# A change to a kernel

A Trainium2 kernel in raw Bass. Each change is traced through the code before it is run; then its result is given, and at the end why.

## The inputs

From the reference program:

~~~python
D_MODEL = 1024
BATCH = 1
SEQ = 512
DEPTH = 2
DEC_BATCH = 8
DEC_SEQ = 16
PAST_LEN = 1024
CHUNK = 64
Q_BLOCK = 128
N_A_LAYERS = max(1, DEPTH // 2)
N_B_LAYERS = DEPTH - N_A_LAYERS
DH_A = 64
H_A = D_MODEL // (2 * DH_A)
DV_A = 2 * DH_A
H_B = 16
DH_B = D_MODEL // H_B
D_FF = ((8 * D_MODEL + 3 * 256 - 1) // (3 * 256)) * 256
ROPE_THETA = 10000.0
EPS = 1e-6
kernel_name = 'yoco_diffattn_stickbreaking_stream_step'
_drawn_inputs = setup_inputs
def setup_inputs(seed: int = 0) -> dict:
    key = jax.random.key(seed)
    ks = jax.random.split(key, 20)
    def nrm(k, shape, scale=1.0):
        return jax.random.normal(k, shape, jnp.float32) * scale
    qkv_cols = 2 * H_A * 2 * DH_A + H_A * DV_A
    return {
        'x_prompt': nrm(ks[0], (BATCH, SEQ, D_MODEL)),
        'x_sample': nrm(ks[1], (DEC_BATCH, DEC_SEQ, D_MODEL)),
        'cache_k_a': nrm(ks[2], (N_A_LAYERS, DEC_BATCH, PAST_LEN, H_A, 2, DH_A)),
        'cache_v_a': nrm(ks[3], (N_A_LAYERS, DEC_BATCH, PAST_LEN, H_A, DV_A)),
        'cache_k_s': nrm(ks[4], (DEC_BATCH, PAST_LEN, H_B, DH_B)),
        'cache_v_s': nrm(ks[5], (DEC_BATCH, PAST_LEN, H_B, DH_B)),
        'norm_mix_g': 1.0 + nrm(ks[6], (DEPTH, D_MODEL), 0.02),
        'norm_ffn_g': 1.0 + nrm(ks[7], (DEPTH, D_MODEL), 0.02),
        'w_qkv_a': nrm(ks[8], (N_A_LAYERS, D_MODEL, qkv_cols), D_MODEL ** -0.5),
        'q_norm_g_a': 1.0 + nrm(ks[9], (N_A_LAYERS, DH_A), 0.02),
        'k_norm_g_a': 1.0 + nrm(ks[10], (N_A_LAYERS, DH_A), 0.02),
        'lambda_a': nrm(ks[11], (N_A_LAYERS, 4, DH_A), 0.1),
        'subln_g_a': 1.0 + nrm(ks[12], (N_A_LAYERS, DV_A), 0.02),
        'w_o_a': nrm(ks[13], (N_A_LAYERS, H_A * DV_A, D_MODEL), (H_A * DV_A) ** -0.5),
        'kv_norm_g': 1.0 + nrm(ks[14], (D_MODEL,), 0.02),
        'w_kv_s': nrm(ks[15], (D_MODEL, 2 * H_B * DH_B), D_MODEL ** -0.5),
        'w_q_b': nrm(ks[16], (N_B_LAYERS, D_MODEL, H_B * DH_B), D_MODEL ** -0.5),
        'w_o_b': nrm(ks[17], (N_B_LAYERS, H_B * DH_B, D_MODEL), (H_B * DH_B) ** -0.5),
        'w_gate_up': nrm(ks[18], (DEPTH, D_MODEL, 2 * D_FF), D_MODEL ** -0.5),
        'w_down': nrm(ks[19], (DEPTH, D_FF, D_MODEL), D_FF ** -0.5),
    }
def setup_inputs(seed=0):
    import zlib
    import numpy as np
    out = dict(_drawn_inputs(seed))
    spreads = {}
    factors = {'norm_ffn_g': 3.348,
     'q_norm_g_a': 3.154,
     'subln_g_a': 4.008,
     'kv_norm_g': 8.28,
     'cache_k_s': 4.686}
    for name, (base, spread) in spreads.items():
        noise = np.random.default_rng([zlib.crc32(name.encode()), seed]).standard_normal(out[name].shape)
        drawn = base * np.exp(spread * noise) if base else spread * noise
        out[name] = __import__('jax').numpy.asarray(drawn.astype(out[name].dtype))
    for name, factor in factors.items():
        out[name] = (out[name] * factor).astype(out[name].dtype)
    return out
~~~

## The kernel

This version passes the check below. Parts that the changes do not touch are left out, as marked.

~~~python
from contextlib import ExitStack, contextmanager
import numpy as np
import concourse.bass as bass
from concourse import mybir
F32 = mybir.dt.float32
F32R = mybir.dt.float32r
ALU = mybir.AluOpType
ACT = mybir.ActivationFunctionType
AX = mybir.AxisListType
P = 128
D = 1024
KT = D // P
SEQ, DEC_B, DEC_T, PAST = 512, 8, 16, 1024
TOK = SEQ + DEC_B * DEC_T
TT = TOK // P
HALF = TOK // 2
DH = 64
D_FF = ((8 * D + 3 * 256 - 1) // (3 * 256)) * 256
UC = 256
QB = SEQ // P
# ... lines 21 to 24 left out
SCALE = DH ** -0.5
# ... lines 26 to 28 left out
C_ID, C_MA, C_MB, C_MS, C_SEL, C_A, C_B, C_COS, C_SIN, C_N = np.cumsum(
# ... lines 30 to 32 left out
class Chain:
    def __init__(self, eng, sem):
        self.eng, self.sem, self.n, self.at = eng, sem, 0, None
    def value(self):
        return self.n if self.at is None else self.at + self.n
    def link(self, ins):
        ins.then_inc(self.sem, 1)
        self.n += 1
        self.eng.wait_ge(self.sem, self.value())
    @contextmanager
    def loop(self, count, steps):
        start = self.n
        with self.eng.Fori(0, count) as i:
            self.at = i * steps if steps else None
            yield i
            assert self.n == start + steps, (self.n - start, steps)
            self.at = None
        self.n = start + count * steps
def program(nc, a_x, a_w, a_ka, a_va, a_ks, a_vs, a_const, a_small, o_y, o_ka, o_va, o_ks, o_vs):
    with ExitStack() as ctx:
        def sem(name):
            return ctx.enter_context(nc.semaphore(name))
        def sb(stack, name, shape, dt=F32):
            return stack.enter_context(nc.sbuf_tensor(name, shape, dt))
        xT = sb(ctx, "xT", [P, KT, TOK])
        work = sb(ctx, "work", [P, KT, TOK])
        qks = sb(ctx, "qks", [P, 2 * KT, P])
        w_raw = sb(ctx, "w_raw", [P, 2, KT, UC])
        w_hi = [sb(ctx, f"w_hi{s}", [P, KT, UC], F32R) for s in range(2)]
        w_lo = [sb(ctx, f"w_lo{s}", [P, KT, UC], F32R) for s in range(2)]
# ... lines 63 to 66 left out
        st = sb(ctx, "st", [P, 96])
        rope_c = sb(ctx, "rope_c", [P, 2, TT, DH])
        rope_s = sb(ctx, "rope_s", [P, 2, TT, DH])
        rows = sb(ctx, "rows", [P, 2, TOK])
        ident = const[:, C_ID:C_ID + P]
        lam = st[:, 0:1]
        neg_lam = st[:, 1:2]
        coef = st[:, 2:3]
        gsub = st[:, 3:4]
        with ExitStack() as s:
            h_hi = sb(s, "h_hi", [P, KT, TOK], F32R)
            h_lo = sb(s, "h_lo", [P, KT, TOK], F32R)
# ... lines 79 to 93 stand in the diff
            kbuf = [sb(s, f"kbuf{g}", [P, 4, PAST]) for g in range(G)]
            vbuf = [sb(s, f"vbuf{g}", [P, KT, 512]) for g in range(G)]
            sp = [sb(s, f"sp{g}", [P, KEYS]) for g in range(G)]
            sw = sb(s, "sw", [P, KEYS])
            swt = [sb(s, f"swt{g}", [P, KT, P]) for g in range(G)]
            swn = [sb(s, f"swn{g}", [DEC_T, P]) for g in range(G)]
            qs = sb(s, "qs", [P, G, 640])
            osb = sb(s, "osb", [32, D])
            vnew = sb(s, "vnew", [DEC_T, G, 512])
            sel_r = [sb(s, f"sel_r{g}", [P, 64]) for g in range(G)]
        with ExitStack() as s:
# ... lines 105 to 109 left out
        ps = ctx.enter_context(nc.psum_tensor("ps", [P, 8, 512], F32))
        def sems(prefix, names):
            return {n: sem(f"{prefix}_{n}") for n in names.split()}
        loaded = sems("in", "const small x raw0 raw1")
        hi_done, lo_done = sem("w_hi_done"), sem("w_lo_done")
        mm = sem("mm")
        act_steps, dve_steps = sem("act_steps"), sem("dve_steps")
        setup = sems("setup", "const lam_in lam_exp done")
        qk = sems("qk", "ev sq ms rstd rot tr tev stored vstored")
        stored = sem("stored")
        settled = sem("settled")
        order = [("qkv", 12, TT), ("oa", 4, 2), ("ff0", sum(CHUNKS) + 4 * len(CHUNKS), 2), ("ks", 4, 2),
# ... lines 122 to 130 left out
        def split_hi(act, ph, j, s):
# ... lines 132 to 137 left out
            nc.scalar.activation(w_hi[s][:, :, :], w_raw[:, s, :, :], ACT.Copy).then_inc(hi_done, 1)
        def split_lo(dve, ph, j, s):
# ... lines 140 to 143 left out
            nc.vector.tensor_tensor(w_lo[s][:, :, :], w_raw[:, s, :, :], w_hi[s][:, :, :].bitcast(F32),
                                    ALU.subtract).then_inc(lo_done, 1)
        def settle(eng):
            eng.sem_inc(settled, 1)
        def mm3(out, s_hi, s_lo, m_hi, m_lo, first, last):
            nc.tensor.matmul(out, s_hi, m_hi, start=first, stop=False, skip_group_check=True)
            nc.tensor.matmul(out, s_hi, m_lo, start=False, stop=False, skip_group_check=True)
            return nc.tensor.matmul(out, s_lo, m_hi, start=False, stop=last, skip_group_check=True)
        class Norm:
            def __init__(self, name, gain, again=False):
                self.gain, self.again = gain, again
                self.s = sems(name, "hi lo" if again else "sq sum ms mean std rstd y hi lo")
# ... lines 156 to 158 left out
            def act(self, act, x_ready, h_free):
                s = self.s
                if not self.again:
                    act.wait_ge(*x_ready)
                    nc.scalar.activation(work[:, :, :], xT[:, :, :], ACT.Square).then_inc(s["sq"], 1)
                    act.wait_ge(s["mean"], 1)
                    nc.scalar.activation(rows[:, 1, :], rows[:, 1, :], ACT.Sqrt).then_inc(s["std"], 1)
                    act.wait_ge(s["y"], 1)
                act.wait_ge(*h_free)
                for t in range(KT):
                    nc.scalar.activation(h_hi[:, t, :], work[:, t, :], ACT.Copy, scale=self.g(t))\
                        .then_inc(s["hi"], 1)
            def dve(self, dve):
                s = self.s
                if not self.again:
                    dve.wait_ge(s["sq"], 1)
                    nc.vector.tensor_reduce(rows[:, 0, :], work[:, :, :].rearrange("p k n -> p n k"),
                                            AX.X, ALU.add).then_inc(s["sum"], 1)
# ... lines 177 to 181 left out
                    nc.vector.reciprocal(rows[:, 0, :], rows[:, 1, :]).then_inc(s["rstd"], 1)
                    dve.wait_ge(s["rstd"], 1)
                    nc.vector.tensor_tensor(work[:, :, :], xT[:, :, :],
                                            rows[:, 0, :].unsqueeze(1).broadcast_to([P, KT, TOK]),
                                            ALU.mult).then_inc(s["y"], 1)
                for t in range(KT):
                    dve.wait_ge(s["hi"], t + 1)
                    nc.vector.scalar_tensor_tensor(h_lo[:, t, :], work[:, t, :], self.g(t),
                                                   h_hi[:, t, :].bitcast(F32), ALU.mult, ALU.subtract)\
                        .then_inc(s["lo"], 1)
            def pe(self, pe):
                if not self.again:
                    pe.wait_ge(self.s["sum"], 1)
                    for h in range(2):
                        last = nc.tensor.matmul(ps[:, h, 0:HALF], ones[:, :],
                                                rows[:, 0, h * HALF:(h + 1) * HALF], start=True, stop=True)
                    last.then_inc(self.s["ms"], 1)
        def token_unit(pe, ph, j, s, ev, ev0, h_ready=None):
# ... lines 200 to 202 left out
            for t in range(TT):
                if ev0 is not None:
                    pe.wait_ge(ev, j * TT + (ev0 + t - TT + 1))
                for k in range(KT):
                    last = mm3(ps[:, t, 0:UC], h_hi[:, k, t * P:(t + 1) * P], h_lo[:, k, t * P:(t + 1) * P],
# ... lines 208 to 219 left out
        def qk_transposes(pe, j):
# ... lines 221 to 223 left out
            for n in range(2):
                for t in range(TT):
                    out = ps[:, 5 + n, t * P:(t + 1) * P] if t < QB else ps[:, 7, n * P:(n + 1) * P]
                    last = nc.tensor.transpose(out, rot[:, t, n * P:(n + 1) * P], ident)
# ... lines 228 to 243 left out
        def qk_dve(dve, ch, j, s, which):
# ... lines 245 to 252 left out
            if not (isinstance(j, int) and j == 0):
                dve.wait_ge(qk["tr"], j)
            if which == 1:
                dve.wait_ge(qk["stored"], (j - 4) * 16) if not (isinstance(j, int) and j == 4) else None
# ... lines 257 to 264 left out
            nc.vector.tensor_tensor(rot, rot, swp, ALU.add).then_inc(qk["rot"], 1)
        def feature_unit(pe, ph, j, s, m_hi, m_lo, kts, bank0, frees, ready=(), ready_last=()):
# ... lines 267 to 269 left out
            for n in range(2):
                if frees[n] is not None:
                    pe.wait_ge(*frees[n])
                for k in range(kts):
# ... lines 274 to 276 left out
                    for i, (w, m) in enumerate(((w_hi[s], m_hi), (w_hi[s], m_lo), (w_lo[s], m_hi))):
                        for h in range(2):
                            last = nc.tensor.matmul(
# ... lines 280 to 282 left out
                last.then_inc(mm, 1)
        def banks(b):
            return ps[:, b:b + 2, 0:HALF]
        def in_pairs(eng, n, step, chain=None, links=0):
# ... lines 287 to 297 left out
        def residual_pe(pe, ph, j0, x0, m_hi, m_lo, kts, ready=(), ready_last=()):
            def step(j, s):
                first = isinstance(j, int) and j == 0
                frees = [(x_done, j * 2 + (x0 + n - 1)) if not (first and x0 == 0) else None for n in range(2)]
                feature_unit(pe, ph, j + j0, s, m_hi, m_lo, kts, 4, frees,
                             ready if first else (), ready_last if first else ())
# ... lines 304 to 306 left out
        def residual_dve(dve, ph, j0):
            def step(j, s):
                split_lo(dve, ph, j + (j0 + 1), 1 - s)
                for n in range(2):
                    dve.wait_ge(mm, tiles_before(ph, j + j0) + (n + 1))
                    x = xT[:, bass.ds(j * 2 + n, 1), :].rearrange("p a (h c) -> p (a h) c", h=2)
                    nc.vector.tensor_tensor(x, banks(4 + 2 * n), x, ALU.add).then_inc(x_done, 1)
            in_pairs(dve, 4, step)
        ff = sems("ff", "gate up hi lo")
        def ffn_pe(pe, ph, f0, x0, h_ready):
            j0 = 0
            for c, n in enumerate(CHUNKS):
                def step(j, s):
                    first = isinstance(j, int) and j == 0 and f0 == 0
                    frees = [None, None] if first else [(ff["gate"], j + f0), (ff["up"], j + f0)]
                    ready = h_ready if isinstance(j, int) and j == 0 and c == 0 else ()
                    feature_unit(pe, ph, j + j0, s, h_hi, h_lo, KT, 0, frees, ready)
                in_pairs(pe, n, step)
                j0, f0 = j0 + n, f0 + n
                residual_pe(pe, ph, j0, x0, gu_hi, gu_lo, n, [(ff["lo"], f0 - 1)], [(ff["lo"], f0)])
                j0, x0 = j0 + 4, x0 + KT
        def ffn_act(act, ph, f0):
            j0 = 0
            for n in CHUNKS:
                def step(j, s):
                    split_hi(act, ph, j + (j0 + 1), 1 - s)
                    act.wait_ge(mm, tiles_before(ph, j + j0) + 1)
                    if not (isinstance(j, int) and j + f0 < 2):
                        act.wait_ge(ff["up"], j + (f0 - 1))
                    nc.scalar.activation(sg[:, s, :].rearrange("p (h c) -> p h c", h=2), banks(0),
                                         ACT.Silu).then_inc(ff["gate"], 1)
                    act.wait_ge(ff["up"], j + (f0 + 1))
                    nc.scalar.activation(gu_hi[:, bass.ds(j, 1), :], gu[:, s:s + 1, :], ACT.Copy)\
                        .then_inc(ff["hi"], 1)
                in_pairs(act, n, step)
# ... lines 342 to 344 left out
        def ffn_dve(dve, ph, f0):
            j0 = 0
            for n in CHUNKS:
                def step(j, s):
                    split_lo(dve, ph, j + (j0 + 1), 1 - s)
                    dve.wait_ge(ff["gate"], j + (f0 + 1))
                    dve.wait_ge(mm, tiles_before(ph, j + j0) + 2)
                    nc.vector.tensor_tensor(gu[:, s, :].rearrange("p (h c) -> p h c", h=2), banks(2),
                                            sg[:, s, :].rearrange("p (h c) -> p h c", h=2), ALU.mult)\
                        .then_inc(ff["up"], 1)
                    dve.wait_ge(ff["up"], j + (f0 + 1))
                    dve.wait_ge(ff["hi"], j + (f0 + 1))
                    nc.vector.tensor_tensor(gu_lo[:, bass.ds(j, 1), :], gu[:, s:s + 1, :],
                                            gu_hi[:, bass.ds(j, 1), :].bitcast(F32), ALU.subtract)\
                        .then_inc(ff["lo"], 1)
                in_pairs(dve, n, step)
# ... lines 361 to 544 stand in the diff
                self.ka, self.va, self.vsrc = ka, va, vnew_src
                self.s = sems("s" + layer, "k0 k1 v0 v1 n0 n1 q s x p wt wev wne pv oev otr o" +
                              (" ln" if self.b else " nm"))
                self.r = 32 if self.b else DEC_T
                self.c = P if self.b else 64
            def schedule(self, eng, chain, links, S, W, V, O):
                S(0, 0)
                W(0, 0)
                loop = chain.loop(DEC_B - 1, links) if chain is not None else eng.Fori(0, DEC_B - 1)
                with loop as b:
                    S(b, 1), V(b, 0), W(b, 1)
# ... lines 556 to 558 left out
            def pool(self, pool, k_begin, v_begin):
                s = self.s
                def load(b, g):
                    n = b * 2 + g
                    if not isinstance(b, int):
                        pool.wait_ge(s["s"], b * 2 + (g - 1))
                        settle(pool)
                    nc.gpsimd.dma_start(kbuf[g][:, :, :].rearrange("p t k -> p (t k)"),
                                        self.ka[bass.ds(n, 1), :, :].rearrange("a p k -> (a p) k"))\
                        .then_inc(s[f"k{g}"], 16)
                    if not isinstance(b, int):
                        pool.wait_ge(s["pv"], b * 2 + (g - 1))
                        settle(pool)
                    nc.gpsimd.dma_start(vbuf[g][:, :, :].rearrange("p t k -> p (t k)"),
                                        self.va[bass.ds(n, 1), :, :].rearrange("a p k -> (a p) k"))\
                        .then_inc(s[f"v{g}"], 16)
                    nc.gpsimd.dma_start(vnew[:, g, :], self.vsrc[bass.ds(b * DEC_T + SEQ, DEC_T),
# ... lines 576 to 584 left out
            def pe(self, pe):
                s = self.s
                def S(b, g):
# ... lines 588 to 597 left out
                    for t in range(4):
                        last = nc.tensor.matmul(ps[:, 2, 0:DEC_T], qs[:, g, t * P:(t + 1) * P],
                                                qks[:, KT + 4 * g + t, bass.ds(b * DEC_T, DEC_T)],
                                                start=t == 0, stop=t == 3 and not self.b, skip_group_check=True)
                    if self.b:
                        last = nc.tensor.matmul(ps[:, 2, 0:DEC_T], constr[:, 0:P], constr[:, C_MS:C_MS + DEC_T],
                                                start=False, stop=True, skip_group_check=True)
                    last.then_inc(s["s"], 1)
                def W(b, g):
# ... lines 607 to 613 left out
                    for k in range(KT + 1):
                        rows = P if k < KT else DEC_T
                        src = sp[g][:, k * P:k * P + rows]
# ... lines 617 to 620 left out
                        if self.b:
                            last = nc.tensor.transpose(out, src, ident)
                        else:
                            last = nc.tensor.matmul(out, src, sel_r[g][:, :], start=True, stop=True,
                                                    skip_group_check=True)
                    last.then_inc(s["wt"], 1)
                def V(b, g):
# ... lines 628 to 633 left out
                    for t in range(4):
# ... lines 635 to 639 left out
                        last = nc.tensor.matmul(out, swn[g][:, t * r:(t + 1) * r], vnew[:, g, t * P:(t + 1) * P],
                                                start=False, stop=True, skip_group_check=True)
                    last.then_inc(s["pv"], 1)
                def O(b):
# ... lines 644 to 646 left out
                    for t in range(KT):
                        last = nc.tensor.transpose(ps[:, 5, 256 + t * r:256 + (t + 1) * r],
                                                   osb[0:r, t * P:(t + 1) * P], const[0:r, 0:r])
                    last.then_inc(s["otr"], 1)
                self.schedule(pe, None, 0, S, W, V, O)
            def act(self, act, ch):
                s = self.s
                z = ps[:, 0:3, :].rearrange("p b c -> p (b c)")[:, 0:KEYS]
                def S(b, g):
# ... lines 656 to 664 left out
                    else:
                        act.wait_ge(s["nm"], n + 1)
                        nc.scalar.activation(sp[g][:, :], z, ACT.Exp, bias=st[:, 16 + g:17 + g], scale=SCALE,
                                             accum_out=st[:, 18 + g:19 + g]).then_inc(s["x"], 1)
                def W(b, g):
                    n = b * 2 + g
                    act.wait_ge(s["wt"], n + 1)
                    if self.b:
                        for h in range(2):
                            last = nc.scalar.activation(
                                swt[g][:, 4 * h:4 * h + 4, :].rearrange("p k c -> p (k c)"),
                                ps[:, 3 + h, :], ACT.Copy)
                    else:
                        last = nc.scalar.activation(swt[g][:, :, 0:64],
# ... lines 679 to 685 left out
            def dve(self, dve, ch, begin):
# ... lines 687 to 716 left out
                        nc.vector.tensor_scalar(m, m, -SCALE, None, ALU.mult).then_inc(s["nm"], 1)
# ... lines 718 to 726 left out
                def O(b):
# ... lines 728 to 730 left out
                    if self.b:
                        nc.vector.tensor_scalar(dst[0:DH], o[0:DH, :, 0:DEC_T], 1.0, None, ALU.mult)
                        last = nc.vector.tensor_scalar(dst[DH:P], o[DH:P, :, DEC_T:], 1.0, None, ALU.mult)
                    else:
                        last = nc.vector.tensor_scalar(dst, o, 1.0, None, ALU.mult)
                    last.then_inc(s["o"], 1)
                self.schedule(dve, ch, 4 if self.b else 6, S, W, lambda b, g: None, O)
        sub = sems("sub", "sq ms mean std rstd y hi lo")
        sqb = [sg, gu]
        def subnorm_act(act, ready):
# ... lines 741 to 747 left out
            for m in range(KT // 2):
# ... lines 749 to 754 left out
                nc.scalar.activation(h_hi[:, 2 * m:2 * m + 2, :], work[:, 2 * m:2 * m + 2, :], ACT.Copy,
                                     scale=gsub).then_inc(sub["hi"], 1)
        def subnorm_pe(pe):
            for m in range(KT // 2):
# ... lines 759 to 761 left out
                for n in range(2):
                    for h in range(2):
                        last = nc.tensor.matmul(ps[:, 4 * (m % 2) + 2 * n + h, 0:HALF], ones[:, :],
                                                sqb[m % 2][:, n, h * HALF:(h + 1) * HALF], start=True, stop=True)
                last.then_inc(sub["ms"], 1)
        def subnorm_dve(dve, ch):
            for m in range(KT // 2):
# ... lines 769 to 771 left out
                nc.vector.tensor_scalar(b.rearrange("p n (h c) -> p (n h) c", h=2),
                                        ps[:, 4 * (m % 2):4 * (m % 2) + 4, 0:HALF], 1.0 / P, EPS,
                                        ALU.mult, ALU.add).then_inc(sub["mean"], 1)
                dve.wait_ge(sub["std"], m + 1)
                ch.link(nc.vector.reciprocal(b, b))
                nc.vector.tensor_tensor(x, x, b, ALU.mult).then_inc(sub["y"], 1)
                dve.wait_ge(sub["hi"], m + 1)
                nc.vector.scalar_tensor_tensor(h_lo[:, 2 * m:2 * m + 2, :], x, gsub,
                                               h_hi[:, 2 * m:2 * m + 2, :].bitcast(F32),
                                               ALU.mult, ALU.subtract).then_inc(sub["lo"], 1)
        kq = sems("b", "kev vev qev hi lo kstored vstored")
        def kq_pe(pe, ph, ev, ready):
            def step(j, s):
                first = isinstance(j, int) and j == 0
                frees = [None, None] if first else [(ev, j * 2 - 1), (ev, j * 2)]
                feature_unit(pe, ph, j, s, h_hi, h_lo, KT, 0, frees, ready if first else ())
            in_pairs(pe, 4, step)
        def kq_act(act, ph, ev, tile0, scale):
            def step(j, s):
                split_hi(act, ph, j + 1, 1 - s)
                for n in range(2):
                    act.wait_ge(mm, tiles_before(ph, j) + (n + 1))
                    t = bass.ds(j * 2 + (tile0 + n), 1)
                    b = 2 * n
                    nc.scalar.activation(qkp[:, t, 0:HALF], ps[:, b:b + 1, 0:HALF], ACT.Copy, scale=scale)
                    nc.scalar.activation(qkp[:, t, HALF:SEQ], ps[:, b + 1:b + 2, 0:SEQ - HALF], ACT.Copy,
                                         scale=scale)
                    nc.scalar.activation(qks[:, t, :], ps[:, b + 1:b + 2, SEQ - HALF:HALF], ACT.Copy,
                                         scale=scale).then_inc(ev, 1)
# ... lines 801 to 808 left out
        def _(sp_):
# ... lines 810 to 823 left out
        def _(pool):
# ... lines 825 to 832 left out
            nc.gpsimd.dma_start(o_va.rearrange("(t p) c -> p t c", p=P), v5[:, :, :]).then_inc(qk["vstored"], 16)
# ... lines 834 to 838 left out
            nc.gpsimd.dma_start(o_ks[:, :, 0:SEQ], qkp[:, KT:2 * KT, :]).then_inc(kq["kstored"], 16)
            nc.gpsimd.dma_start(o_ks[:, :, SEQ:TOK], qks[:, KT:2 * KT, :]).then_inc(kq["kstored"], 16)
            pool.wait_ge(kq["vev"], 4 * TT)
            nc.gpsimd.dma_start(o_vs.rearrange("(t p) c -> p t c", p=P), v5[:, :, :]).then_inc(kq["vstored"], 16)
# ... lines 843 to 847 left out
        def _(act):
            ch = Chain(act, act_steps)
            act.wait_ge(loaded["const"], 16)
            nc.scalar.activation(constr[:, :], const[:, 0:C_SEL], ACT.Copy).then_inc(setup["const"], 1)
            act.wait_ge(setup["lam_in"], 1)
            nc.scalar.activation(st[:, 4:6], st[:, 4:6], ACT.Exp).then_inc(setup["lam_exp"], 1)
# ... lines 854 to 856 left out
            with act.Fori(0, 3) as i:
# ... lines 858 to 862 left out
            for j in range(8, 12):
                split_hi(act, "qkv", j + 1, 1 - j % 2)
                token_evac(act, "qkv", j, lambda t: v5[:, t, (j - 8) * UC:(j - 7) * UC], qk["ev"])
# ... lines 866 to 869 left out
            sa.act(act, ch)
            subnorm_act(act, (sa.s["o"], DEC_B))
            residual_act(act, "oa", 0)
            norms["ffn0"].act(act, (x_done, X_OA), (x_done, X_OA))
            ffn_act(act, "ff0", 0)
            norms["kv"].act(act, (x_done, X_F0), (x_done, X_F0))
            kq_act(act, "ks", kq["kev"], KT, 1.0)
            def vs_step(j, s):
                split_hi(act, "vs", j + 1, 1 - s)
                token_evac(act, "vs", j, lambda t: v5[:, t, bass.ds(j * UC, UC)], kq["vev"])
            in_pairs(act, 4, vs_step)
# ... lines 881 to 886 stand in the diff
            for t in range(KT):
                nc.scalar.activation(h_hi[:, t, :], work[:, t, :], ACT.Copy).then_inc(kq["hi"], 1)
            residual_act(act, "ob", 0)
            norms["ffn1"].act(act, (x_done, X_OB), (x_done, X_OB))
            ffn_act(act, "ff1", sum(CHUNKS))
        @block.vector
        def _(dve):
            ch = Chain(dve, dve_steps)
            nc.vector.memset(ones[:, :], 1.0)
            dve.wait_ge(loaded["small"], 16)
            l4 = small[:, S_LAM:S_N].rearrange("p (a b d) -> p a b d", a=2, b=2)
            tmp = rows[:, 0, 0:2 * DH].rearrange("p (a d) -> p a d", a=2)
            ch.link(nc.vector.tensor_tensor(tmp, l4[:, :, 0, :], l4[:, :, 1, :], ALU.mult))
            nc.vector.tensor_reduce(st[:, 4:6], tmp, AX.X, ALU.add).then_inc(setup["lam_in"], 1)
            dve.wait_ge(setup["lam_exp"], 1)
            ch.link(nc.vector.scalar_tensor_tensor(lam, st[:, 4:5], LAM_INIT, st[:, 5:6], ALU.add, ALU.subtract))
            nc.vector.tensor_scalar(neg_lam, lam, -1.0, None, ALU.mult)
            dve.wait_ge(loaded["const"], 16)
            nc.vector.scalar_tensor_tensor(coef, const[:, C_B:C_B + 1], lam, const[:, C_A:C_A + 1],
                                           ALU.mult, ALU.add)
            nc.vector.tensor_scalar(gsub, small[:, S_SUB:S_SUB + 1], 1.0 - LAM_INIT, None, ALU.mult)
            cos = const[:, C_COS:C_SIN].rearrange("p (t d) -> p t d", t=TT)
            sin = const[:, C_SIN:C_N].rearrange("p (t d) -> p t d", t=TT)
            for w in range(2):
                g = [small[:, S_QK + w * DH + 32 * h:S_QK + w * DH + 32 * h + 32].unsqueeze(1)
                     .broadcast_to([P, TT, 32]) for h in range(2)]
                nc.vector.tensor_tensor(rope_c[:, w, :, 0:32], cos, g[0], ALU.mult)
                nc.vector.tensor_tensor(rope_c[:, w, :, 32:64], cos, g[1], ALU.mult)
                nc.vector.scalar_tensor_tensor(rope_s[:, w, :, 0:32], sin, -1.0, g[1], ALU.mult, ALU.mult)
                last = nc.vector.tensor_tensor(rope_s[:, w, :, 32:64], sin, g[0], ALU.mult)
            last.then_inc(setup["done"], 1)
# ... lines 918 to 920 left out
            for which in range(2):
# ... lines 922 to 941 left out
            for t in range(KT):
                dve.wait_ge(kq["hi"], t + 1)
                nc.vector.tensor_tensor(h_lo[:, t, :], work[:, t, :], h_hi[:, t, :].bitcast(F32), ALU.subtract)\
                    .then_inc(kq["lo"], 1)
# ... lines 946 to 949 left out
        def _(pe):
# ... lines 951 to 953 left out
            pe.wait_ge(norms["mix0"].s["lo"], KT)
# ... lines 955 to 1050 left out
    def split(a, *tail):
        return a[:SEQ].reshape(1, SEQ, *tail), a[SEQ:].reshape(DEC_B, DEC_T, *tail)
    y, ka, va = split(tokens["y"], D), split(tokens["ka"], 8, 2, DH), split(tokens["va"], 8, P)
    ks, vs = split(tokens["ks"], 16, DH), split(tokens["vs"], 16, DH)
    return (y[0], y[1], ka[0][None], va[0][None], ks[0], vs[0], ka[1][None], va[1][None], ks[1], vs[1])
~~~

## The check

Each version is built for the chip and then run in the instruction-level simulator with its race detector on. The run must end, and the outputs must be finite and agree with the reference within bounds. A version can fail by a data race, a semaphore race, a deadlock, NaN or inf, wrong values, a read of memory that it has not written, or a refusal by the build. The simulator fills memory that was never written with NaN and refuses most reads of bytes that still belong to an earlier tile. The race detector takes semaphore waits and drains, with what follows from them, as order. Queue order serves between TensorE's matmuls and transposes, except in the row-tile case below; on another engine it does not order a compute instruction's write after an earlier compute instruction's read, whatever the distance. It also counts as data races, when nothing orders them, two engines on one PSUM bank and 32-partition quadrant, reads included; two matmuls from different row tiles of one tiling mode into one bank and quadrant; and two Pool instructions in which different Q7 cores both read or both write the same 16 partitions, the cores being counted from each operand's start partition. A wait on an engine's compute instruction covers its earlier compute instructions. Most reads of SBUF or PSUM bytes last written under another tensor's name are refused, padding included.

## Change 1, to the kernel above

~~~diff
--- before.py
+++ after.py
@@ -79,15 +79,11 @@
             qkp = sb(s, "qkp", [P, 2 * KT, SEQ])
             v5 = sb(s, "v5", [P, TT, D])
         with ExitStack() as s:
-            qp_hi = sb(s, "qp_hi", [P, 2, SEQ], F32R)
-            qp_lo = sb(s, "qp_lo", [P, 2, SEQ], F32R)
-            kp_hi = sb(s, "kp_hi", [P, SEQ], F32R)
-            kp_lo = sb(s, "kp_lo", [P, SEQ], F32R)
-            vp_hi = sb(s, "vp_hi", [P, 2, QB, P], F32R)
-            vp_lo = sb(s, "vp_lo", [P, 2, QB, P], F32R)
-            wt_hi = sb(s, "wt_hi", [P, 2, 2, QB, P], F32R)
-            wt_lo = sb(s, "wt_lo", [P, 2, 2, QB, P], F32R)
-            pw = sb(s, "pw", [P, 2, SEQ])
+            qp0 = [sb(s, f"qp0_{x}", [P, 2, SEQ], F32R) for x in ("hi", "lo")]
+            kp0 = [sb(s, f"kp0_{x}", [P, SEQ], F32R) for x in ("hi", "lo")]
+            vp0 = [sb(s, f"vp0_{x}", [P, QB, P], F32R) for x in ("hi", "lo")]
+            wt = [sb(s, f"wt_{x}", [P, 2, 2, QB, P], F32R) for x in ("hi", "lo")]
+            pw = sb(s, "pw", [P, 2, 2, SEQ])
             sb(s, "pad_qkv", [P, 2 * KT * SEQ + TT * D])
             pp = sb(s, "pp", [P, 2, 2, SEQ])
         with ExitStack() as s:
@@ -361,184 +357,231 @@
                 j0, f0 = j0 + n, f0 + n
                 residual_dve(dve, ph, j0)
                 j0 += 4
+        w_flat = [x[1][:, :, :].rearrange("p k c -> p (k c)") for x in (w_hi, w_lo)]
+        qp = [[x[:, :, :] for x in qp0],
+              [x[:, 0:2 * SEQ].rearrange("p (c n) -> p c n", c=2) for x in w_flat]]
+        kp = [[x[:, :] for x in kp0], [x[:, 2 * SEQ:3 * SEQ] for x in w_flat]]
+        vp = [[x[:, :, :] for x in vp0],
+              [x[:, 3 * SEQ:4 * SEQ].rearrange("p (j n) -> p j n", j=QB) for x in w_flat]]
         class Prompt:
             def __init__(self, layer):
                 self.b = layer == "B"
-                self.s = sems("p" + layer, "zero hi lo s nm p w tr thi tlo pv o" + (" ln sub" if self.b else ""))
-                self.preps = 5 if self.b else 4
+                self.s = sems("p" + layer, "zero hi lo s p tr thi tlo pv o" + (" ln sub" if self.b else " nm w"))
                 self.maps = 2 if self.b else 1
-            def prep(self, t):
+            @staticmethod
+            def wait(eng, which, value):
+                if not (isinstance(value, int) and value <= 0):
+                    eng.wait_ge(which, value)
+            def zero(self, pool):
+                for r in range(2):
+                    for x in qp[r]:
+                        nc.gpsimd.memset(x.bitcast(F32), 0.0).then_inc(self.s["zero"], 1)
+            def walk(self, eng, start, chain, links, step, end):
+                start()
+                def tiles(t):
+                    for r in range(2):
+                        for i in range(QB):
+                            step(t + r, r, i)
+                tiles(0)
+                if chain is not None:
+                    with chain.loop(KT // 2 - 2, links) as a:
+                        tiles(a * 2 + 2)
+                else:
+                    with eng.Fori(0, KT // 2 - 2) as a:
+                        tiles(a * 2 + 2)
+                tiles(KT - 2)
+                end()
+            @staticmethod
+            def ahead(t, r, i, d):
+                t2, i2 = t + (i + d) // QB, (i + d) % QB
+                if isinstance(t2, int) and t2 >= KT:
+                    return None
+                return t2, (r + (i + d) // QB) % 2, i2
+            @staticmethod
+            def prep(t, r):
                 for c in range(2):
-                    r = slice(c * DH, (c + 1) * DH)
-                    yield (qp_hi[r, c:c + 1, :], qp_lo[r, c:c + 1, :], qkp[r, bass.ds(t, 1), :])
-                yield (kp_hi[:, :].unsqueeze(1), kp_lo[:, :].unsqueeze(1), qkp[:, bass.ds(t + KT, 1), :])
-                for c in range(self.maps):
-                    w = P // self.maps
-                    yield (vp_hi[:, c, :, c * w:(c + 1) * w], vp_lo[:, c, :, c * w:(c + 1) * w],
-                           v5[:, 0:QB, bass.ds(t * P + c * w, w)])
-            def zero(self, pool):
-                for x in (qp_hi[:, :, :], qp_lo[:, :, :]):
-                    nc.gpsimd.memset(x.bitcast(F32), 0.0).then_inc(self.s["zero"], 1)
-                if self.b:
-                    for x in (vp_hi[:, :, :, :], vp_lo[:, :, :, :]):
-                        nc.gpsimd.memset(x.bitcast(F32), 0.0).then_inc(self.s["zero"], 1)
-            def pe_s(self, pe, t, i):
-                s, n = self.s, (i + 1) * P
+                    rows = slice(c * DH, (c + 1) * DH)
+                    yield qp[r][0][rows, c:c + 1, :], qp[r][1][rows, c:c + 1, :], qkp[rows, bass.ds(t, 1), :]
+                yield kp[r][0].unsqueeze(1), kp[r][1].unsqueeze(1), qkp[:, bass.ds(t + KT, 1), :]
+                yield vp[r][0], vp[r][1], v5[:, 0:QB, bass.ds(t * P, P)]
+            def pe_s(self, pe, t, r, i):
+                s, n, q = self.s, (i + 1) * P, slice(i * P, (i + 1) * P)
+                if i == 0:
+                    pe.wait_ge(s["lo"], t * 4 + 3)
                 for c in range(2):
-                    if i >= 2:
-                        if self.b:
-                            pe.wait_ge(s["sub"], t * 4 + (i - 1))
-                        else:
-                            pe.wait_ge(s["p"], t * 8 + (2 * (i - 2) + c + 1))
+                    if self.b:
+                        self.wait(pe, s["sub"], t * 4 + (i - 1))
+                    else:
+                        self.wait(pe, s["p"], t * 8 + (2 * (i - 2) + c + 1))
                     b = 2 * (i % 2) + c
-                    q = slice(i * P, (i + 1) * P)
-                    mm3(ps[:, b, 0:n], qp_hi[:, c, q], qp_lo[:, c, q], kp_hi[:, 0:n], kp_lo[:, 0:n], True, False)
+                    mm3(ps[:, b, 0:n], qp[r][0][:, c, q], qp[r][1][:, c, q], kp[r][0][:, 0:n], kp[r][1][:, 0:n],
+                        True, False)
                     m = C_MB if self.b else C_MA
                     nc.tensor.matmul(ps[:, b, q], constr[:, 0:P], constr[:, m:m + P], start=False, stop=True,
                                      skip_group_check=True).then_inc(s["s"], 1)
             def pe_t(self, pe, t, i):
                 s = self.s
-                if self.b:
-                    pe.wait_ge(s["p"], t * 4 + (i + 1))
-                else:
-                    pe.wait_ge(s["w"], t * 4 + (i + 1))
-                    if i >= 2:
-                        pe.wait_ge(s["tlo"], t * 4 + (i - 1))
+                pe.wait_ge(s["p" if self.b else "w"], t * 4 + (i + 1))
+                self.wait(pe, s["tlo"], t * 4 + (i if self.b else i - 1))
                 for c in range(self.maps):
                     for j in range(i + 1):
-                        src = pp[:, i % 2, c, j * P:(j + 1) * P] if self.b else pw[:, i % 2, j * P:(j + 1) * P]
+                        src = (pp if self.b else pw)[:, i % 2, c, j * P:(j + 1) * P]
                         b = 4 + (c if self.b else i % 2)
                         last = nc.tensor.transpose(ps[:, b, j * P:(j + 1) * P], src, ident)
                 last.then_inc(s["tr"], 1)
-            def pe_pv(self, pe, t, i):
-                s = self.s
+            def pe_pv(self, pe, t, r, i):
+                s = self.s
+                if i == 0:
+                    pe.wait_ge(s["lo"], t * 4 + 4)
+                    self.wait(pe, s["o"], t if self.b else t - 1)
                 pe.wait_ge(s["tlo"], t * 4 + (i + 1))
-                n = self.maps * (i + 1)
-                for k in range(n):
-                    c, j = divmod(k, i + 1)
-                    last = mm3(ps[:, 6, i * P:(i + 1) * P], vp_hi[:, c, j, :], vp_lo[:, c, j, :],
-                               wt_hi[:, i % 2, c, j, :], wt_lo[:, i % 2, c, j, :], k == 0, k == n - 1)
+                for c in range(self.maps):
+                    b = 6 + (c if self.b else r)
+                    for j in range(i + 1):
+                        last = mm3(ps[:, b, i * P:(i + 1) * P], vp[r][0][:, j, :], vp[r][1][:, j, :],
+                                   wt[0][:, i % 2, c, j, :], wt[1][:, i % 2, c, j, :], j == 0, j == i)
                 last.then_inc(s["pv"], 1)
             def pe(self, pe):
-                s = self.s
-                with pe.Fori(0, KT) as t:
-                    pe.wait_ge(s["lo"], t * self.preps + self.preps)
-                    self.pe_s(pe, t, 0)
-                    self.pe_s(pe, t, 1)
-                    for i in range(QB):
-                        self.pe_t(pe, t, i)
-                        if i + 2 < QB:
-                            self.pe_s(pe, t, i + 2)
-                        self.pe_pv(pe, t, i)
-            def act_exp(self, act, t, i):
-                s, n, r = self.s, (i + 1) * P, i % 2
+                def start():
+                    self.pe_s(pe, 0, 0, 0)
+                    self.pe_s(pe, 0, 0, 1)
+                def step(t, r, i):
+                    if nxt := self.ahead(t, r, i, 2):
+                        self.pe_s(pe, *nxt)
+                    self.pe_t(pe, t, i)
+                    if i > 0:
+                        self.pe_pv(pe, t, r, i - 1)
+                    elif not (isinstance(t, int) and t == 0):
+                        self.pe_pv(pe, t - 1, 1 - r, QB - 1)
+                self.walk(pe, start, None, 0, step, lambda: self.pe_pv(pe, KT - 1, 1, QB - 1))
+            def act_exp(self, act, t, r, i):
+                s, n, k = self.s, (i + 1) * P, i % 2
                 for c in range(2):
                     act.wait_ge(s["nm"], t * 8 + (2 * i + c + 1))
-                    if i >= 2:
-                        act.wait_ge(s["w"], t * 4 + (i - 1))
-                    nc.scalar.activation(pp[:, r, c, 0:n], ps[:, 2 * r + c, 0:n], ACT.Exp,
-                                         bias=st[:, 8 + 2 * r + c:9 + 2 * r + c], scale=SCALE,
-                                         accum_out=st[:, 12 + 2 * r + c:13 + 2 * r + c]).then_inc(s["p"], 1)
-            def act_ln(self, act, ch, t, i):
-                s, n, r = self.s, (i + 1) * P, i % 2
+                    self.wait(act, s["w"], t * 4 + (i - 1))
+                    nc.scalar.activation(pp[:, k, c, 0:n], ps[:, 2 * k + c, 0:n], ACT.Exp,
+                                         bias=st[:, 8 + 2 * k + c:9 + 2 * k + c], scale=SCALE,
+                                         accum_out=st[:, 12 + 2 * k + c:13 + 2 * k + c]).then_inc(s["p"], 1)
+            def act_ln(self, act, ch, t, r, i):
+                s, n, k = self.s, (i + 1) * P, i % 2
                 act.wait_ge(s["s"], t * 8 + (2 * i + 2))
-                if i >= 2:
-                    act.wait_ge(s["tr"], t * 4 + (i - 1))
-                x = pp[:, r, :, 0:n]
-                ch.link(nc.scalar.activation(x, ps[:, 2 * r:2 * r + 2, 0:n], ACT.Abs))
+                self.wait(act, s["tr"], t * 4 + (i - 1))
+                x = pp[:, k, :, 0:n]
+                ch.link(nc.scalar.activation(x, ps[:, 2 * k:2 * k + 2, 0:n], ACT.Abs))
                 ch.link(nc.scalar.activation(x, x, ACT.Exp, scale=-1.0))
                 nc.scalar.activation(x, x, ACT.Ln, bias=1.0).then_inc(s["ln"], 1)
-            def act_p(self, act, t, i):
-                s, n, r = self.s, (i + 1) * P, i % 2
+            def act_p(self, act, t, r, i):
+                s, n, k = self.s, (i + 1) * P, i % 2
                 act.wait_ge(s["sub"], t * 4 + (i + 1))
-                nc.scalar.activation(pp[:, r, :, 0:n], pw[:, :, 0:n], ACT.Exp).then_inc(s["p"], 1)
+                nc.scalar.activation(pp[:, k, :, 0:n], pw[:, k, :, 0:n], ACT.Exp).then_inc(s["p"], 1)
+            def blocks(self, i):
+                b = 4 if self.b else 4 + i % 2
+                return ps[:, b:b + self.maps, 0:(i + 1) * P].rearrange("p b (j q) -> p b j q", q=P)
             def act_thi(self, act, t, i):
                 s = self.s
                 act.wait_ge(s["tr"], t * 4 + (i + 1))
-                if i >= 2:
-                    act.wait_ge(s["pv"], t * 4 + (i - 1))
-                b = 4 if self.b else 4 + i % 2
-                nc.scalar.activation(wt_hi[:, i % 2, 0:self.maps, 0:i + 1, :],
-                                     ps[:, b:b + self.maps, 0:(i + 1) * P].rearrange("p b (j q) -> p b j q", q=P),
-                                     ACT.Copy).then_inc(s["thi"], 1)
+                self.wait(act, s["pv"], t * 4 + (i - 1))
+                nc.scalar.activation(wt[0][:, i % 2, 0:self.maps, 0:i + 1, :], self.blocks(i), ACT.Copy)\
+                    .then_inc(s["thi"], 1)
+            def act_o(self, act, t, r):
+                act.wait_ge(self.s["pv"], t * 4 + 4)
+                if self.b:
+                    nc.scalar.activation(work[0:DH, bass.ds(t, 1), 0:SEQ], ps[0:DH, 6:7, :], ACT.Copy)
+                    last = nc.scalar.activation(work[DH:P, bass.ds(t, 1), 0:SEQ], ps[DH:P, 7:8, :], ACT.Copy)
+                else:
+                    last = nc.scalar.activation(work[:, bass.ds(t, 1), 0:SEQ], ps[:, 6 + r:7 + r, :], ACT.Copy)
+                last.then_inc(self.s["o"], 1)
             def act(self, act, ch, begin):
                 s = self.s
-                act.wait_ge(s["zero"], 2 * self.maps)
-                for w in begin:
-                    act.wait_ge(*w)
-                with ch.loop(KT, 8 if self.b else 0) as t:
-                    for hi, _, src in self.prep(t):
-                        nc.scalar.activation(hi, src, ACT.Copy).then_inc(s["hi"], 1)
-                    for i in range(2):
-                        self.act_ln(act, ch, t, i) if self.b else self.act_exp(act, t, i)
-                    for i in range(QB):
-                        if self.b:
-                            self.act_p(act, t, i)
-                        self.act_thi(act, t, i)
-                        if i + 2 < QB:
-                            self.act_ln(act, ch, t, i + 2) if self.b else self.act_exp(act, t, i + 2)
-                    act.wait_ge(s["pv"], t * 4 + 4)
-                    nc.scalar.activation(work[:, bass.ds(t, 1), 0:SEQ], ps[:, 6:7, :], ACT.Copy)\
-                        .then_inc(s["o"], 1)
-            def dve_max(self, dve, ch, t, i):
-                s, n, r = self.s, (i + 1) * P, i % 2
+                def split(t, r, ks):
+                    for k, (hi, _, src) in enumerate(self.prep(t, r)):
+                        if k in ks:
+                            if k == 3:
+                                self.wait(act, s["pv"], (t - 1) * 4)
+                            nc.scalar.activation(hi, src, ACT.Copy).then_inc(s["hi"], 1)
+                def scores(t, r, i):
+                    self.act_ln(act, ch, t, r, i) if self.b else self.act_exp(act, t, r, i)
+                def start():
+                    act.wait_ge(s["zero"], 4)
+                    for w in begin:
+                        act.wait_ge(*w)
+                    split(0, 0, (0, 1, 2, 3))
+                    scores(0, 0, 0)
+                    scores(0, 0, 1)
+                    if self.b:
+                        self.act_p(act, 0, 0, 0)
+                def step(t, r, i):
+                    if not (isinstance(t, int) and t == KT - 1) and i in (0, 1):
+                        split(t + 1, 1 - r, ((0, 1, 2), (3,))[i])
+                    if nxt := self.ahead(t, r, i, 2):
+                        scores(*nxt)
+                    if self.b and (nxt := self.ahead(t, r, i, 1)):
+                        self.act_p(act, *nxt)
+                    self.act_thi(act, t, i)
+                    if i == 0 and not (isinstance(t, int) and t == 0):
+                        self.act_o(act, t - 1, 1 - r)
+                self.walk(act, start, ch, 16 if self.b else 0, step, lambda: self.act_o(act, KT - 1, 1))
+            def dve_max(self, dve, ch, t, r, i):
+                s, n, k = self.s, (i + 1) * P, i % 2
                 for c in range(2):
                     dve.wait_ge(s["s"], t * 8 + (2 * i + c + 1))
-                    m = st[:, 8 + 2 * r + c:9 + 2 * r + c]
-                    ch.link(nc.vector.reduce_max(m, ps[:, 2 * r + c, 0:n], AX.X))
+                    m = st[:, 8 + 2 * k + c:9 + 2 * k + c]
+                    ch.link(nc.vector.reduce_max(m, ps[:, 2 * k + c, 0:n], AX.X))
                     nc.vector.tensor_scalar(m, m, -SCALE, None, ALU.mult).then_inc(s["nm"], 1)
-            def dve_combine(self, dve, ch, t, i):
-                s, n, r = self.s, (i + 1) * P, i % 2
+            def dve_combine(self, dve, ch, t, r, i):
+                s, n, k = self.s, (i + 1) * P, i % 2
                 dve.wait_ge(s["p"], t * 8 + (2 * i + 2))
-                if i >= 2:
-                    dve.wait_ge(s["tr"], t * 4 + (i - 1))
-                l = st[:, 12 + 2 * r:14 + 2 * r]
+                self.wait(dve, s["tr"], t * 4 + (i - 1))
+                l = st[:, 12 + 2 * k:14 + 2 * k]
+                w = pw[:, k, 0, 0:n]
                 ch.link(nc.vector.reciprocal(l, l))
                 nc.vector.tensor_scalar(l[:, 1:2], l[:, 1:2], neg_lam, None, ALU.mult)
-                ch.link(nc.vector.tensor_scalar(pw[:, r, 0:n], pp[:, r, 0, 0:n], l[:, 0:1], None, ALU.mult))
-                nc.vector.scalar_tensor_tensor(pw[:, r, 0:n], pp[:, r, 1, 0:n], l[:, 1:2], pw[:, r, 0:n],
-                                               ALU.mult, ALU.add).then_inc(s["w"], 1)
-            def dve_sub(self, dve, ch, t, i):
-                s, n, r = self.s, (i + 1) * P, i % 2
+                ch.link(nc.vector.tensor_scalar(w, pp[:, k, 0, 0:n], l[:, 0:1], None, ALU.mult))
+                nc.vector.scalar_tensor_tensor(w, pp[:, k, 1, 0:n], l[:, 1:2], w, ALU.mult, ALU.add)\
+                    .then_inc(s["w"], 1)
+            def dve_sub(self, dve, ch, t, r, i):
+                s, n, k = self.s, (i + 1) * P, i % 2
+                dve.wait_ge(s["s"], t * 8 + (2 * i + 2))
+                self.wait(dve, s["p"], t * 4 + (i - 1))
+                z, x = ps[:, 2 * k:2 * k + 2, 0:n], pw[:, k, :, 0:n]
+                ch.link(nc.vector.tensor_scalar(x, z, 0.0, None, ALU.max))
                 dve.wait_ge(s["ln"], t * 4 + (i + 1))
-                if i >= 1:
-                    dve.wait_ge(s["p"], t * 4 + i)
-                z = ps[:, 2 * r:2 * r + 2, 0:n]
-                ch.link(nc.vector.tensor_scalar(pw[:, :, 0:n], z, 0.0, None, ALU.max))
                 for c in range(2):
-                    rev = slice(n - 1, None, -1)
-                    x = pw[:, c, 0:n][:, ::-1]
-                    last = nc.vector.tensor_tensor_scan(x, pp[:, r, c, 0:n][:, ::-1], x, 0.0, ALU.add, ALU.add)
+                    y = x[:, c, ::-1]
+                    last = nc.vector.tensor_tensor_scan(y, pp[:, k, c, 0:n][:, ::-1], y, 0.0, ALU.add, ALU.add)
                 ch.link(last)
-                nc.vector.tensor_tensor(pw[:, :, 0:n], z, pw[:, :, 0:n], ALU.subtract).then_inc(s["sub"], 1)
+                nc.vector.tensor_tensor(x, z, x, ALU.subtract).then_inc(s["sub"], 1)
             def dve_tlo(self, dve, t, i):
                 s = self.s
                 dve.wait_ge(s["thi"], t * 4 + (i + 1))
-                b = 4 if self.b else 4 + i % 2
                 m = slice(0, self.maps)
-                nc.vector.tensor_tensor(wt_lo[:, i % 2, m, 0:i + 1, :],
-                                        ps[:, b:b + self.maps, 0:(i + 1) * P].rearrange("p b (j q) -> p b j q", q=P),
-                                        wt_hi[:, i % 2, m, 0:i + 1, :].bitcast(F32), ALU.subtract)\
+                nc.vector.tensor_tensor(wt[1][:, i % 2, m, 0:i + 1, :], self.blocks(i),
+                                        wt[0][:, i % 2, m, 0:i + 1, :].bitcast(F32), ALU.subtract)\
                     .then_inc(s["tlo"], 1)
             def dve(self, dve, ch):
                 s = self.s
-                dve.wait_ge(s["zero"], 2 * self.maps)
-                with ch.loop(KT, 8 if self.b else 16) as t:
-                    for k, (hi, lo, src) in enumerate(self.prep(t)):
-                        dve.wait_ge(s["hi"], t * self.preps + (k + 1))
-                        nc.vector.tensor_tensor(lo, src, hi.bitcast(F32), ALU.subtract).then_inc(s["lo"], 1)
-                    for i in range(2):
-                        self.dve_sub(dve, ch, t, i) if self.b else self.dve_max(dve, ch, t, i)
+                def split(t, r, ks):
+                    for k, (hi, lo, src) in enumerate(self.prep(t, r)):
+                        if k in ks:
+                            dve.wait_ge(s["hi"], t * 4 + (k + 1))
+                            nc.vector.tensor_tensor(lo, src, hi.bitcast(F32), ALU.subtract).then_inc(s["lo"], 1)
+                scores = self.dve_sub if self.b else self.dve_max
+                def start():
+                    dve.wait_ge(s["zero"], 4)
+                    split(0, 0, (0, 1, 2, 3))
+                    scores(dve, ch, 0, 0, 0)
+                    scores(dve, ch, 0, 0, 1)
                     if not self.b:
-                        self.dve_combine(dve, ch, t, 0)
-                    for i in range(QB):
-                        if not self.b and i + 2 < QB:
-                            self.dve_max(dve, ch, t, i + 2)
-                        self.dve_tlo(dve, t, i)
-                        if self.b and i + 2 < QB:
-                            self.dve_sub(dve, ch, t, i + 2)
-                        if not self.b and i + 1 < QB:
-                            self.dve_combine(dve, ch, t, i + 1)
+                        self.dve_combine(dve, ch, 0, 0, 0)
+                def step(t, r, i):
+                    if not (isinstance(t, int) and t == KT - 1) and i in (0, 1):
+                        split(t + 1, 1 - r, ((0, 1, 2), (3,))[i])
+                    if nxt := self.ahead(t, r, i, 2):
+                        scores(dve, ch, *nxt)
+                    if not self.b and (nxt := self.ahead(t, r, i, 1)):
+                        self.dve_combine(dve, ch, *nxt)
+                    self.dve_tlo(dve, t, i)
+                self.walk(dve, start, ch, 16 if self.b else 32, step, lambda: None)
         class Sample:
             def __init__(self, layer, ka, va, vnew_src):
                 self.b = layer == "B"
@@ -881,6 +924,7 @@
             norms["mix1"].act(act, (x_done, X_F0), (mm, tiles_before("qb", 0)))
             kq_act(act, "qb", kq["qev"], 0, SCALE)
             act.wait_ge(kq["qev"], KT)
+            nc.scalar.preload_act_table_set("natural_log_exp_and_others")
             pb.act(act, ch, [])
             sbb.act(act, ch)
             act.wait_ge(sbb.s["o"], DEC_B)
~~~

### Trace

1. The hunks in order.
 - Buffers: the prompt tensors become pairs `qp0`, `kp0`, `vp0`, `wt`. `vp0` loses its factor 2 and `pw` gains one.
 - Second split slot: `w_flat` views `w_hi[1]` and `w_lo[1]` as `qp[1]`, `kp[1]`, `vp[1]`.
 - `Prompt`: semaphore names change, with nm and w only for A and ln and sub only for B. `walk` software-pipelines across tiles.
 - `prep`: four parts, alternating slot r.
 - PE: S uses banks 0-3, T banks 4-5, PV banks 6-7.
 - ACT: `act_exp`, `act_ln`, `act_p`, `act_thi`, new `act_o`.
 - DVE: `dve_max`, `dve_combine`, `dve_sub` with its waits moved, `dve_tlo`.
 - The ACT stream gains `preload_act_table_set(...)` before `pb.act`.

2. Do the overlays still line up? Bytes before the pad, old: 8192 (qp) + 4096 (kp) + 8192 (vp) + 16384 (wt) + 4096 (pw) = 40960. New: 8192 + 4096 + 4096 + 16384 + 8192 = 40960. `h_hi` and `h_lo` take 2 x 20480 = 40960, so the pad still starts there and `pp` keeps its place. `w_hi[1]` has 8 x 256 = 2048 elements, and the views end at 4 x 512 = 2048. Both close exactly.

3. Is w slot 1 free during the prompt phases? The qkv units end at j=11, which sits in slot 1. `split_hi(act, "qkv", j + 1, 1 - j % 2)` puts the next phase's first unit in slot 0. qb ends at j=3, also slot 1. The Pool memsets of `qp` must follow the last PE reads of slot 1; the call site of `zero` is left out, so the step rests on nothing unseen and stops there. ACT waits `s["zero"]` at 4, which matches four memsets. The bytes keep the names `w_hi1` and `w_lo1`.

4. Loop counts. `tiles(0)` covers t=0,1; the loop gives a=0,1, so t=2..5; `tiles(6)` covers 6,7. Each body has 8 steps. Links per body: A on DVE has 2 in `dve_max` and 2 in `dve_combine`, so 32. B on DVE has 2 in `dve_sub`, so 16. B on ACT has 2 in `act_ln`, so 16. These equal the arguments passed, and the assertion in `Chain.loop` holds.

5. Split slot reuse. At step(t,r,0) ACT overwrites `qp[1-r]` and `kp[1-r]`, last read by S of tile t-1, i=3. ACT already handled scores (t-1,3) at step (t-1,1), through nm in A or `s["s"]` in B, so those reads are done. For `vp`, target tile 2 waits pv >= 4, all of tile 0. DVE writes the lo parts after `s["hi"]`, which carries the same order. PE waits lo >= t*4+3 for S and t*4+4 for PV. All close.

6. Layer A score banks. `pe_s` at t=1, i=0, c=0 waits p >= 8-4+1 = 5, the exp of (0, i=2, c=0), which last used bank 0. At i=1 it waits 7, the exp of i=3. The exp follows nm, which follows DVE's `reduce_max` of the same bank, so ACT and DVE never meet there. `st[:, 8+..]` is rewritten only after s, hence after p. `pp[k]` is rewritten after w of i-2. `pw[k]` is rewritten after tr of i-2.

7. Transposes and PV. A alternates banks 4 and 5, and `tlo >= t*4+i-1` covers i-2. B reuses banks 4 and 5 each time and waits t*4+i, covering i-1. `act_thi` reads before `dve_tlo` by the wait on thi. `wt` is rewritten after pv of i-2. PV of A alternates banks 6 and 7 and waits o >= t-1, tile t-2 evacuated. B uses both and waits o >= t. Each PV block completes before the next `start` clears the bank's bits, so sums are kept.

8. Can the streams lock? At step (t,i), PE issues S(i+2) needing p(i) or sub(i), T(i) needing w or p, then PV(i-1) needing tlo(i-1). ACT does scores(i+2), then thi(i). DVE does scores(i+2), A's combine(i+1), then tlo(i). Split k=3 at step (t,1) waits for PV (t-1,3), which PE issues at step (t,0) from the already finished tlo. `act_o(t-1)` stands in ACT's step (t,0), ahead of PE's need at step (t,1). No cycle appears.

9. Layer B scores on banks 2k and 2k+1. ACT runs `act.wait_ge(s["s"], t * 8 + (2 * i + 2))`, waits tr, then `ACT.Abs` reading `ps[:, 2 * k:2 * k + 2, 0:n]`. DVE runs `dve.wait_ge(s["s"], t * 8 + (2 * i + 2))`, waits p of i-2, then `tensor_scalar(x, z, 0.0, None, ALU.max)` with `z` the same slice. The `dve.wait_ge(s["ln"], ...)` now stands after that read; the old code had it before. Does anything else order the two? At t=0, i=0 both wait s >= 2, and the tr and p waits are skipped as values <= 0. PE's wait on lo precedes s and orders neither reader after the other. Abs's first completion signals are the chain count, which ACT alone waits on, and ln, which DVE waits on too late. DVE's first read signals only its own chain, and sub comes later.

10. Is a shared read a fault? The Trainium skill's page "PSUM — Partial Sum Buffer" says two engines may not access one bank and quadrant at once, ACT and DVE reads against each other included, and a collision can return wrong data. The check counts it likewise. For t=0, i=0 the banks are 0 and 1, all four quadrants, columns 0:128. The pair is unordered at every B tile; in the first it is released by the same increment of s.

11. Remaining B places. `act_p` reads `pw[:, k]` after sub, and `dve_sub` rewrites it after p of i-2. `pp[k]` is rewritten after tr of i-2. The later subtract reads `z` after ln, so it is ordered behind Abs. `act_o` takes rows 0:64 from bank 6 and 64:128 from bank 7, matching the two maps against the full `vp`. The Trainium skill does not say whether the builder's preload call is accepted, though it lists a set of that name with exp and ln.

12. Weighing: layer A's new pipeline traces clean in the printed lines. Layer B has an unordered ACT and DVE read of the same score banks, and it does not depend on data. The forecast is a data race by PSUM bank conflict between `ACT.Abs` and the `ALU.max` read in `dve_sub`, at the first score pair of layer B.

Verdict before the run: it fails with a data race (chance of passing: 4 in 100).

### Result

The version failed with a data race.

~~~text
PsumBankConflict: PSUM bank conflict (core 0): Activation READ(ps) and the earlier DVE READ(ps) both use PSUM bank 0, partitions 0-31, and nothing orders them: the earlier instruction is DVE instruction #724 and engine Activation is only synchronized with DVE instructions through #722.
Prior Instruction I-3950 : DVE TensorScalarPtr wait:S[pB_s]>=2 out=[dt.float32@pw_set:[[2048, 128], [512, 2], [1, 128]]] in=[dt.float32@ps_set:[[4096, 128], [512, 2], [1, 128]], 0] op0=AluOpType.max reverse0=False op1=AluOpType.bypass reverse1=False apply_transpose=False is_tensor_scalar_addr=False is_scalar_tensor_tensor=False is_tensor_tensor_scan=False negate_second_output=False  update:S[dve_steps]++1
Current Instruction I-1477 : ACT Activation wait:S[pB_s]>=2 out=[dt.float32@pp_set:[[2048, 128], [512, 2], [1, 128]]] in=[dt.float32@ps_set:[[4096, 128], [512, 2], [1, 128]], 0, 1, 0] func=ActivationFunctionType.Abs  update:S[act_steps]++1
~~~

## Trying a fix

Steps 9 and 10 found this. DVE #724 is the max read of bank 0, I-1477 the `ACT.Abs` read; both start at `S[pB_s]>=2`, and Activation is ordered only through DVE #722. The `ln` wait must precede the max again.

~~~diff
--- before.py
+++ after.py
@@ -544,7 +544,7 @@
                 dve.wait_ge(s["s"], t * 8 + (2 * i + 2))
                 self.wait(dve, s["p"], t * 4 + (i - 1))
+                dve.wait_ge(s["ln"], t * 4 + (i + 1))
                 z, x = ps[:, 2 * k:2 * k + 2, 0:n], pw[:, k, :, 0:n]
                 ch.link(nc.vector.tensor_scalar(x, z, 0.0, None, ALU.max))
-                dve.wait_ge(s["ln"], t * 4 + (i + 1))
                 for c in range(2):
                     y = x[:, c, ::-1]
~~~

`ln` comes after `ACT.Abs` through the chain links, so both DVE reads of `z` follow the ACT read. The next writes to those banks wait on `sub`. Link counts stay at 16, and ACT's `ln` needs no DVE event that the moved wait delays, since the scan already needed `ln`. What remains is a later fault in layer B that this one hid, such as the handover of banks 6 and 7 to the sample phase in left-out lines. Chance of passing: 86 in 100.

The patched version passed the check.

The run confirms that the race was the one fault the check refuses; the patched version was not run on a chip. The patch cures it, but with more order than needed: the `ALU.max` read now waits for `Exp` and `Ln` too, where the end of `ACT.Abs` would do. It gives up the freedom of that read to run beside the `Exp` and `Ln` of the same scores; the rest of the change stays. The forecast's remark on the handover of banks 6 and 7 guessed at left-out lines, and no such fault showed.

## Why change 1 failed

The deciding rule is that two engines may not use one PSUM bank and 32-partition quadrant unordered, two reads included. The check states it, and so does the Trainium skill's PSUM page. Before the change, the `ln` wait stood above both DVE reads and protected them.

The fault can also appear on a chip: the PSUM page reports that ACT and DVE reads that overlap on one bank and quadrant raise `PSUM_COLLISION`, status 1004, and mostly return wrong data. Whether these two overlap there is not run.

The trace in hindsight. The forecast before the first run was right. Steps 9 and 10 decided it, and both hold: one noticed where the ln wait now stands, the other supplied the bank rule. Recounted: 40960 bytes on both sides of the overlay, links of 32, 16 and 16, p values 5 and 7, and pv >= 4 for target tile 2. Step 3 left open where `zero` is called, and step 11 left open the preload call. The patch touches neither and the patched version passes, so the check accepts both. No second fault showed.

To carry over. When a wait is moved below a PSUM access, check whether it was also the only order between that access and another engine's access to the same bank and 32-partition quadrant; two reads need an order too.
